# A change to a kernel

A Trainium2 kernel in Tile. Each change is traced through the code before it is run; then its result is given, and at the end why.

## The reference

~~~python
import numpy as np
def setup_inputs():
    batch, n_heads, seq_t, seq_s, channels = 8, 12, 512, 512, 64
    return {
        "x": np.random.randn(batch, n_heads, seq_t, channels).astype(np.float32),
        "y": np.random.randn(batch, n_heads, seq_s, channels).astype(np.float32),
    }
def reference(x: np.ndarray, y: np.ndarray) -> np.ndarray:
    return np.einsum('bhtc,bhsc->bhts', x, y).astype(np.float32)
import numpy as _np_drawn
_drawn = setup_inputs
def setup_inputs():
    _np_drawn.random.seed(105514959)
    return _drawn()
~~~

## The kernel

This version passes the check below.

~~~python
from contextlib import ExitStack
import concourse.bass as bass
import concourse.tile as tile
from concourse import bass_utils, mybir
from concourse._compat import with_exitstack
@with_exitstack
def kernel_body(
    ctx: ExitStack,
    tc: tile.TileContext,
    x: bass.AP,
    y: bass.AP,
    out: bass.AP,
):
    nc = tc.nc
    B, H, T, C = x.shape
    _, _, S, _ = y.shape
    P = 128
    G = 16
    Q = P // G
    R = T // Q
    NG = B * H // G
    NH = 2 * NG
    V = G // 4
    K = 8
    E = R // K
    D = 32
    SLOTS = 5
    N = K * S
    SINGLE = 2 * V - 2
    ALONE = [2, 3, 4, 5]
    SHARED = V * NH - V
    PAIRS = 4
    LATE = 10
    ROUND = [1, 2, 0]
    ROUNDS = [ROUND[n % 3] for n in range(LATE)]
    while len(ROUNDS) < (V * NH - SINGLE) // 2:
        ROUNDS += [PAIRS - 1, *ROUND[LATE % 3:], *ROUND[:LATE % 3]]
    LAST = 2 * ROUNDS[(V * NH - SINGLE) // 2 - 1]
    CUT = [S, 3 * S]
    LEFT = 2 * S
    fp32 = mybir.dt.float32
    bf16 = mybir.dt.bfloat16
    u32 = mybir.dt.uint32
    COPY = mybir.ActivationFunctionType.Copy
    assert C == 2 * D and S == T and R == 2 * D and Q * V == D
    assert N == R * C and NG > 2
    xf, yf, of = (a.rearrange("b h t c -> (b h t c)") for a in (x, y, out))
    xv, yv = (a.rearrange("(g p n) -> g p n", p=P, n=N) for a in (xf, yf))
    ov = of.rearrange("(o u h q n) -> o h q u n", u=2, h=V, q=Q * E, n=N)
    ow = of.rearrange("(o a j q n) -> o j q a n", a=4, j=2, q=Q * E, n=N)
    def buffer(name, width, dtype):
        return nc.alloc_sbuf_tensor(name, [P, width], dtype)[:, :]
    room = buffer("room", 2 * PAIRS * N, fp32)
    pairs = [room[:, 2 * n * N:2 * (n + 1) * N] for n in range(PAIRS)]
    slots = [p[:, j * N:(j + 1) * N] for p in pairs for j in range(2)]
    def spare(g, lo, hi):
        return slots[SLOTS + g - 1][:, lo * N // 4:hi * N // 4]
    spares = range(1, 2 * PAIRS - SLOTS + 1)
    xks = [
        spare(g, 0, 2).bitcast(bf16) if g in spares else buffer(f"xk{g}", R * C, bf16)
        for g in range(NG - 1)
    ]
    ybs = [
        [
            spare(g, 2 + h, 3 + h).bitcast(u32) if g in spares else buffer(f"yb{h}{g}", R // 2 * D, u32)
            for g in range(NG - 1 + h)
        ]
        for h in range(2)
    ]
    xbs = [buffer(f"xb{half}", K * E * D, u32) for half in range(2)]
    xTs = [buffer(f"xT{i}", K * D * E, u32) for i in range(2)]
    yTs = [buffer(f"yT{i}", D * R // 2, u32) for i in range(2)]
    pms = [nc.alloc_psum_tensor(f"pm{i}", [P, 4, S], fp32)[:, :, :] for i in range(2)]
    turns = [(0, 5), (5, 3), (8, 8)]
    engines = {"act": nc.scalar, "dve": nc.vector, "pool": nc.gpsimd, "pe": nc.tensor, "sp": nc.sync}
    sems, ticks, snaps, writer, readers = {}, {}, {}, {}, {}
    known, own = {e: {} for e in engines}, {e: {} for e in engines}
    def need(name, points, told=True):
        best = {}
        for p, v in points:
            if known[name].get(p, 0) < v:
                best[p] = max(best.get(p, 0), v)
        for p, v in list(best.items()):
            if any(snaps[q, w].get(p, 0) >= v for q, w in best.items() if q != p):
                del best[p]
        for p, v in best.items():
            if told:
                engines[name].wait_ge(sems[p], v)
            known[name][p] = v
            for q, w in snaps[p, v].items():
                known[name][q] = max(known[name].get(q, 0), w)
    def promise(name, reads, writes):
        points = [writer[r] for r in (*reads, *writes) if r in writer]
        points += [v for w in writes for v in readers.get(w, ())]
        if name == "pool" and name in ticks:
            points.append((name, ticks[name]))
        return points
    def record(name, p, step, reads, writes, queue=False):
        at = (p, ticks.get(p, 0) + step)
        ticks[p] = at[1]
        if not queue:
            own[name][p] = at[1]
        snaps[at] = {**known[name], **own[name], p: at[1]}
        for r in reads:
            readers.setdefault(r, []).append(at)
        for w in writes:
            writer[w], readers[w] = at, []
    def signal(p):
        if p not in sems:
            sems[p] = nc.alloc_semaphore(p)
        return sems[p]
    def emit(name, make, reads=(), writes=(), dma=None, by=None, step=1):
        need(name, promise(name, reads, writes))
        p = by or name
        if dma is not None:
            p, step = f"dma{dma}", 16
        made = make().then_inc(signal(p), step)
        record(name, p, step, reads, writes, dma is not None)
        return made.ins.name
    late = [f"dma{LAST}", "dmapool"]
    for p in late:
        signal(p)
    loaded = {}
    places = [0, 4, 3, 1, 2, 0, 4, 3, 1, 2, 4, 3]
    first = [0, 1, 2, 4, 0, 1]
    heads = [0, 2, 1, 3]
    held = {
        SLOTS + g - 1: [[("xk", g)], [("yb", h, g, ch) for h in range(2) for ch in range(2)]]
        for g in spares
    }
    in_front = ["dve", "pool", "dve", "act"]
    def copy(name, dst, src, reads, writes, by=None):
        emit(
            name,
            lambda: nc.scalar.activation(dst, src, COPY)
            if name == "act"
            else engines[name].tensor_copy(dst, src),
            reads,
            writes,
            by=by,
        )
    def both(*ids):
        return [("slot", i, pm) for i in ids for pm in range(2)]
    def place(ap, pattern):
        name = ap.tensor.name
        return mybir.PhysicalAccessPattern(
            ap=pattern, offset=ap.offset, dtype=ap.dtype, memref=name, memsetref=f"{name}_set"
        )
    def transfer(name, dst, src, to=None, of=None):
        to = to or dst.ap
        of = of or [src.ap[0], *[[1, 1]] * (len(to) - len(src.ap)), *src.ap[1:]]
        return engines[name].add_instruction(
            mybir.InstDMACopy(
                name=nc.get_next_instruction_name(),
                engine=engines[name].engine,
                ins=[place(src, of)],
                outs=[place(dst, to)],
                mode="Copy",
                cce_op=mybir.AluOpType.bypass,
                queue={"sp": "qSPDynamicHW", "pool": "qPoolDynamic"}[name],
            )
        )
    def load(n):
        i = loaded[n] = places[n]
        return emit(
            "sp",
            lambda: nc.sync.dma_start(slots[i], (yv if n % 2 else xv)[n // 2]),
            writes=both(i),
            dma=i,
        )
    def compress(n):
        i = loaded.pop(n)
        g = n // 2
        if n % 2 == 0:
            xk = g % (NG - 1)
            copy("act", xks[xk], slots[i], both(i), [("xk", xk)])
            return
        ys = slots[i].rearrange("p (r c) -> p r c", c=C)
        for half in range(2):
            b = g % (NG - 1 + half)
            yv2 = ybs[half][b].bitcast(bf16).rearrange("p (j c w) -> p j w c", j=R // 2, w=2)
            for ch in range(2):
                copy(
                    in_front[2 * half + ch] if n < 2 * NG - 1 or ch == 0 else "pool",
                    yv2[ch * 64:(ch + 1) * 64],
                    ys[half * 64:(half + 1) * 64, :, ch * D:(ch + 1) * D].rearrange(
                        "p (j w) c -> p j w c", w=2
                    ),
                    both(i),
                    [("yb", half, b, ch)],
                )
    def mix(i, name, part):
        g, half = divmod(i, 2)
        ch, u = divmod(part, 2)
        lo = half * 64 + u * D
        xk = g % (NG - 1)
        xv2 = xbs[half].bitcast(bf16).rearrange("p (k e c u) -> p k e c u", k=K, e=E, u=2)
        copy(
            name,
            xv2[part * D:(part + 1) * D, :, :, :, u],
            xks[xk].rearrange("p (e k c) -> p k e c", e=E, k=K)[lo:lo + D, :, :, ch * D:(ch + 1) * D],
            [("xk", xk)],
            [("xb", half, part)],
        )
    def transposes(i):
        g, half = divmod(i, 2)
        b = g % (NG - 1 + half)
        emit(
            "dve",
            lambda: nc.vector.transpose(
                xTs[half].rearrange("p (k r e) -> p k e r", k=K, e=E),
                xbs[half].rearrange("p (k e c) -> p k e c", k=K, e=E),
            ),
            [("xb", half, part) for part in range(4)],
            [("xT", half)],
        )
        emit(
            "dve",
            lambda: nc.vector.transpose(
                yTs[half].rearrange("p (r j) -> p j r", r=D),
                ybs[half][b].rearrange("p (j c) -> p j c", c=D),
            ),
            [("yb", half, b, ch) for ch in range(2)],
            [("yT", half)],
            by="made",
            step=V,
        )
    def products(half, h, k):
        xT = xTs[half].bitcast(bf16).rearrange("p (k h m) -> p k h m", k=K, h=V)
        yT = yTs[half].bitcast(bf16)
        for j in range(4):
            last = nc.tensor.matmul(
                pms[k // 4][:, j, :], xT[:, k + j, h, :], yT[:, h * S:(h + 1) * S],
                start=True, stop=True,
            )
        return last
    def all_products():
        with nc.Fori(1, V * NH + 1, 2 * V, engines=[nc.tensor.engine]) as first:
            for half in range(2):
                for j, h in enumerate(heads):
                    at = half * V + j
                    if j == 0:
                        nc.tensor.wait_ge(sems["made"], first + (half * V + V - 1))
                    for p in range(2):
                        nc.tensor.wait_ge(sems[f"free{p}"], first + at)
                        products(half, h, 4 * p).then_inc(signal("pe"), 1)
    def part(name, dst, src, k, reads, dma):
        assert src.ap[0][1] == 2 * k and dst.ap[0][1] == k
        emit(
            name, lambda: transfer(name, dst, src, dst.ap),
            reads=reads, dma=dma,
        )
    def shares(o, s):
        to, mine = ov[o // V, heads[o % V]], slots[s]
        def odd(name, b, e, k, lo, hi):
            p = 4 * e + 32 * b + (32 if e > 7 else 0)
            n = 2 * k
            dst = to[p // 2:p // 2 + n, 1, lo:hi].rearrange("(k i) n -> k i n", i=2)
            part(name, dst, mine[p + 1:p + 2 * n:2, lo:hi], k, both(s), "pool" if name == "pool" else s)
        for b in range(2):
            for e, k in turns:
                odd("pool", b, e, k, 0, N if e else CUT[b])
        for b in range(2):
            odd("sp", b, 0, 4, CUT[b], N - b * LEFT)
    remade = [
        (1, CUT[1], (N - LEFT - CUT[1]) // 3, 4, 13, 3, 0),
        (1, N - LEFT, LEFT, 20, 8, 5, 0),
        (0, CUT[0], (N - CUT[0]) // 8, 4, 0, 8, 0),
    ]
    def lies(e):
        return 4 * e + (32 if e > 7 else 0)
    def again():
        half, h = SHARED // V % 2, heads[SHARED % V]
        xT = xTs[half].bitcast(bf16)
        yT = yTs[half].bitcast(bf16)
        for b, first, width, n, e, k, skip in remade:
            for q in range(4 * k // n - 1, -1, -1):
                begin, end = first + q * width, first + (q + 1) * width
                cuts = sorted({begin, end, *range(begin + (S - skip) % S, end, S), *(c for c in range(0, N, S) if begin < c < end)})
                top = lies(e) + (q + 1) * n
                for lo, hi in zip(cuts, cuts[1:]):
                    stop = (lo // S * V + h) * P + 32 * b + 20
                    at = lo - begin + skip
                    assert at // S == (hi - begin + skip - 1) // S
                    last = nc.tensor.matmul(
                        pms[0][:top, at // S, at % S:at % S + hi - lo],
                        xT[:, stop - top:stop],
                        yT[:, h * S + lo % S:h * S + lo % S + hi - lo], start=True, stop=True,
                    )
        return last
    def rest():
        half = SHARED // V % 2
        to = ov[SHARED // V, heads[SHARED % V]]
        top = lies(16)
        mine = xks[0][:top].bitcast(fp32)[:, :LEFT]
        emit("pe", again, [("xT", half), ("yT", half)], [("pm", 0)])
        copy("dve", mine, pms[0][:top, :LEFT // S].rearrange("p j s -> p (j s)"), [("pm", 0)], [("xk", 0)])
        for b, first, width, n, e, k, skip in sorted(remade, key=lambda r: r[4]):
            row, pieces = 16 * b + 10 - n // 2, 4 * k // n
            dst = to[row:row + n // 2, 1, first:first + pieces * width]
            dst = dst.rearrange("i (k n) -> k i n", k=k) if n == 4 else dst.rearrange("(k i) n -> k i n", k=k)
            p = lies(e)
            part("pool", dst, mine[p + 1:p + 4 * k:2, skip:skip + width], k, [("xk", 0)], "pool")
    def store(o):
        i, j = divmod(o, V)
        if o == SHARED:
            s = 2 * ROUNDS[(o - SINGLE) // 2]
            shares(o, s)
        elif o == SHARED + 1:
            n = ROUNDS[(o - SINGLE) // 2]
            emit(
                "sp", lambda: transfer("sp", ow[i, heads[j - 1]][:, :2], pairs[n][::2]),
                reads=both(2 * n, 2 * n + 1), dma=2 * n,
            )
            emit(
                "sp", lambda: transfer("sp", ov[i, heads[j]][:, 1], slots[2 * n + 1][1::2]),
                reads=both(2 * n + 1), dma=2 * n + 1,
            )
        elif o in ALONE:
            s = first[o]
            emit("sp", lambda: nc.sync.dma_start(ov[i, heads[j]], slots[s]), reads=both(s), dma=s)
        elif o % 2:
            n = first[o] // 2 if o < SINGLE else ROUNDS[(o - SINGLE) // 2]
            emit(
                "sp", lambda: transfer("sp", ow[i, heads[j - 1]], pairs[n]),
                reads=both(2 * n, 2 * n + 1), dma=2 * n,
            )
    def result(o):
        s = first[o] if o < SINGLE else 2 * ROUNDS[(o - SINGLE) // 2] + o % 2
        ot = slots[s].rearrange("p (r s) -> p r s", s=S)
        for k in range(0, K, 4):
            pm = k // 4
            half = o // V % 2
            reads, writes = [("xT", half), ("yT", half)], [("pm", pm)]
            signal("pe")
            need("pe", promise("pe", reads, writes), told=False)
            record("pe", "pe", 1, reads, writes)
            copy(
                "dve" if o == V * NH - 1 else "act", ot[:, k:k + 4, :], pms[pm],
                [("pm", pm)], [("slot", s, pm), *(held[s][pm] if s in held else ())], by=f"free{pm}",
            )
        store(o)
    def prepare(i):
        if i < NH:
            transposes(i)
        if i + 1 < NH:
            for part in range(4):
                mix(i + 1, "dve", part)
    for n in range(SLOTS):
        tc.no_tile_sem_insts.add(load(n))
    tc.close()
    tc.compile()
    for p in range(2):
        nc.scalar.nop().then_inc(signal(f"free{p}"), 1)
        ticks[f"free{p}"] = 1
    for half, name in enumerate(("dve", "pool")):
        emit(
            name,
            lambda: engines[name].memset(xbs[half], 0.0),
            writes=[("xb", half, part) for part in range(4)],
        )
    for n in range(2 * NG):
        if n > 7:
            result(n - 8)
        compress(n)
        mix(n // 4, "pool", n % 4)
        if n == 4:
            transposes(0)
        if n < 5:
            load(n + SLOTS)
        elif n in (6, 8):
            load(n // 2 + 7)
        if n == 9:
            transposes(1)
    prepare(2)
    for o in range(V, V * NH):
        result(o)
        if o % V == V - 1:
            prepare(o // V + 2)
    all_products()
    rest()
    emit("sp", nc.sync.nop)
    for points in ([p for p in sems if p not in late], late):
        need("pool", [(p, ticks[p]) for p in points])
        numbers = [sems[p].num for p in points]
        assert max(numbers) - min(numbers) == len(points) - 1
        nc.gpsimd.sem_clear(range(min(numbers), max(numbers) + 1))
_INS = ['x', 'y']
_OUTS = [((8, 12, 512, 512), 'float32')]
def kernel(**inputs):
    import numpy as _np
    import concourse.bacc as _bacc
    import concourse.tile as _tile
    from concourse import mybir as _mybir
    from concourse.bass_utils import run_bass_kernel_spmd as _run
    nc = _bacc.Bacc("TRN2", target_bir_lowering=False, num_devices=1)
    arrays, args = {}, []
    for name in _INS:
        a = _np.ascontiguousarray(inputs[name])
        if a.dtype.kind in "iu":
            a = a.astype(_np.int64)
        arrays[f"in_{name}_dram"] = a
        args.append(nc.dram_tensor(f"in_{name}_dram", a.shape, _mybir.dt.from_np(a.dtype), kind="ExternalInput").ap())
    for i, (shape, dtype) in enumerate(_OUTS):
        dt = _mybir.dt.from_np(_np.dtype(dtype))
        args.append(nc.dram_tensor(f"out_{i}_dram", shape, dt, kind="ExternalOutput").ap())
    with _tile.TileContext(nc) as tc:
        kernel_body(tc, *args)
    r = _run(nc, [arrays], core_ids=[0])
    got = tuple(r.results[0][f"out_{i}_dram"] for i in range(len(_OUTS)))
    return got[0]
~~~

## The check

Each version is built for the chip and then run in the instruction-level simulator with its race detector on. The run must end, and the outputs must be finite and agree with the reference within bounds. A version can fail by a data race, a semaphore race, a deadlock, NaN or inf, wrong values, a read of memory that it has not written, or a refusal by the build. The simulator fills memory that was never written with NaN and refuses most reads of bytes that still belong to an earlier tile. Tile gives a tile its slot at its first write; tiles of one tag take their slots in the order in which the code first writes them, while other ready work may be reordered; a deadlock over slots is found when the kernel is built. The race detector takes semaphore waits and drains, with what follows from them, as order. Queue order serves between TensorE's matmuls and transposes, except in the row-tile case below; on another engine it does not order a compute instruction's write after an earlier compute instruction's read, whatever the distance. It also counts as data races, when nothing orders them, two engines on one PSUM bank and 32-partition quadrant, reads included; two matmuls from different row tiles of one tiling mode into one bank and quadrant; and two Pool instructions in which different Q7 cores both read or both write the same 16 partitions, the cores being counted from each operand's start partition. A wait on an engine's compute instruction covers its earlier compute instructions. Most reads of SBUF or PSUM bytes last written under another tensor's name are refused, padding included.

## Change 1, to the kernel above

~~~diff
--- before.py
+++ after.py
@@ -36,7 +36,6 @@
     while len(ROUNDS) < (V * NH - SINGLE) // 2:
         ROUNDS += [PAIRS - 1, *ROUND[LATE % 3:], *ROUND[:LATE % 3]]
     LAST = 2 * ROUNDS[(V * NH - SINGLE) // 2 - 1]
-    CUT = [S, 3 * S]
     LEFT = 2 * S
     fp32 = mybir.dt.float32
     bf16 = mybir.dt.bfloat16
@@ -71,6 +70,7 @@
     xTs = [buffer(f"xT{i}", K * D * E, u32) for i in range(2)]
     yTs = [buffer(f"yT{i}", D * R // 2, u32) for i in range(2)]
     pms = [nc.alloc_psum_tensor(f"pm{i}", [P, 4, S], fp32)[:, :, :] for i in range(2)]
+    passed = buffer("passed", 16, u32)
     turns = [(0, 5), (5, 3), (8, 8)]
     engines = {"act": nc.scalar, "dve": nc.vector, "pool": nc.gpsimd, "pe": nc.tensor, "sp": nc.sync}
     sems, ticks, snaps, writer, readers = {}, {}, {}, {}, {}
@@ -123,7 +123,7 @@
     loaded = {}
     places = [0, 4, 3, 1, 2, 0, 4, 3, 1, 2, 4, 3]
     first = [0, 1, 2, 4, 0, 1]
-    heads = [0, 2, 1, 3]
+    heads = [1, 3, 0, 2]
     held = {
         SLOTS + g - 1: [[("xk", g)], [("yb", h, g, ch) for h in range(2) for ch in range(2)]]
         for g in spares
@@ -252,20 +252,26 @@
         )
     def shares(o, s):
         to, mine = ov[o // V, heads[o % V]], slots[s]
-        def odd(name, b, e, k, lo, hi):
+        def odd(name, b, e, k, hi=N):
             p = 4 * e + 32 * b + (32 if e > 7 else 0)
             n = 2 * k
-            dst = to[p // 2:p // 2 + n, 1, lo:hi].rearrange("(k i) n -> k i n", i=2)
-            part(name, dst, mine[p + 1:p + 2 * n:2, lo:hi], k, both(s), "pool" if name == "pool" else s)
+            dst = to[p // 2:p // 2 + n, 1, :hi].rearrange("(k i) n -> k i n", i=2)
+            part(name, dst, mine[p + 1:p + 2 * n:2, :hi], k, both(s), "pool" if name == "pool" else s)
         for b in range(2):
             for e, k in turns:
-                odd("pool", b, e, k, 0, N if e else CUT[b])
+                if e:
+                    odd("pool", b, e, k)
+                else:
+                    emit(
+                        "pool", lambda: transfer("pool", passed[:2 * k], xbs[0][:2 * k, :16]),
+                        [("xb", 0, 0)], ["passed"], "pool",
+                    )
         for b in range(2):
-            odd("sp", b, 0, 4, CUT[b], N - b * LEFT)
+            odd("sp", b, 0, 4, N - b * LEFT)
     remade = [
-        (1, CUT[1], (N - LEFT - CUT[1]) // 3, 4, 13, 3, 0),
+        (1, 0, (N - LEFT) // 3, 4, 13, 3, 0),
         (1, N - LEFT, LEFT, 20, 8, 5, 0),
-        (0, CUT[0], (N - CUT[0]) // 8, 4, 0, 8, 0),
+        (0, 0, N // 8, 4, 0, 8, 0),
     ]
     def lies(e):
         return 4 * e + (32 if e > 7 else 0)
~~~

### Trace

1. The diff, in order.
 - `CUT` is removed.
 - `passed = buffer("passed", 16, u32)` adds an SBUF tensor of 64 bytes per partition.
 - `heads` becomes `[1, 3, 0, 2]`. This touches output head indices, `xT`/`yT` slices and the `ow` index.
 - `shares` drops the Pool stores for `e == 0` and adds a Pool DMA from `xbs[0]` to `passed` on `dmapool`. The SP shares now start at column 0.
 - `remade` starts at column 0, with widths 1024, 1024 and 512. This touches `pms[0]`, `xks[0]` and the final stores.

2. Constants: NG=6, NH=12, V=4, K=8, E=8, N=4096, S=512, SINGLE=6, SHARED=44, LEFT=1024. `CUT` was `[512, 1536]`. Its printed uses were in `odd`, its calls and `remade`, and all of them are rewritten, so no name is left undefined.

3. Space, in bytes per partition:
 - `room` 131072
 - `xk0` and `xk4` 16384
 - five separate `yb` buffers 20480
 - `xbs` 16384
 - `xTs` 16384
 - `yTs` 8192

 The total is 208896, and 208960 with `passed`. The Trainium skill's SBUF page gives about 208 KiB usable. It fits by about 3,900 bytes.

4. Does `heads` break `ow[i, heads[j - 1]]`, whose dimension `j` has size 2? Stores use j=1 and j=3, giving `heads[0]`=1 and `heads[2]`=0, both legal. Index 1 selects a*2+1 = 1, 3, 5, 7, which is (u0,h1), (u0,h3), (u1,h1), (u1,h3). The slots of that pair hold `heads[0]`=1 and `heads[1]`=3. For j=3 the heads are 0 and 2 under index 0. `all_products` enumerates the same list. Values agree.

5. Do the recomputed matmuls slice in range? For o=44, half=1 and h=1. `stop = (lo // S * V + h) * P + 32 * b + 20`.
 - First entry, b=1, q=2, top=84+12=96. Its lo is 2048 and 2560, so k is 4 and 5.
 - First entry, q=0, lo=0: stop=128+52=180, top=88, start 92.
 - Third entry, b=0, q=0, lo=0: stop=148, top=4. At q=7: lo=3584, stop=29*128+20=3732, top=32.

 All starts are positive and all stops lie below 4096. With the former h=0, b=0, lo=0 the stop would be only 20, so the new head gives the room needed.

6. Do PSUM rows survive later writes? Tops run 96, 92, 88, then 84, then 32, 28, ..., 4, each writing from row 0. Rows 84 to 95 hold three pieces of 1024 columns, rows 64 to 83 hold the n=20 piece, and rows 0 to 31 hold eight pieces of 512 columns in bank 0. Every top is lower than the last, so each kept strip stays above later writes. Each matmul has `start=True` and one bank; `at` is 0 or 512. Rows 0 to 95 of both banks are written before the copy to `xks[0]`, so nothing unwritten is read.

7. Is the output covered exactly once? With b=0, SP writes rows 0 to 7 of u=1 for columns 0..4096; the third entry gives row 8, two rows, all columns. With b=1, SP writes rows 16 to 23 for 0..3072; the first entry writes rows 24 and 25 for 0..3072; the second writes rows 16 to 25 for 3072..4096. The other turns start at rows 10 and 32 for b=0, 26 and 48 for b=1. No overlap and no hole. The shapes satisfy `part`: 16 partitions with k=8, 6 with k=3, 10 with k=5.

8. Are the new DMA's source bytes written and settled? `xbs[0]` is memset by DVE in full. `("xb", 0, 0)` was last written by `mix(10)` on DVE in `prepare(9)`, at o=31. No later mix uses half 0 after i=10. The read list supplies that DVE point, and the source and destination are both 10 partitions of 16 u32. The read is ordered.

9. What does the destination `passed` cause? The loop `for b in range(2): for e, k in turns:` issues on Pool with these counts on `dmapool`:
 - b=0, e=0: `passed`, tick 16; `record` sets `writer["passed"] = ("dmapool", 16)`.
 - b=0, e=5: store, tick 32.
 - b=0, e=8: store, tick 48.
 - b=1, e=0: `passed` again.

 At the fourth, `promise` includes `writer[r]` for the write, the point `("dmapool", 16)`.

10. Could `need` drop that point? `known["pool"]` has no `dmapool` entry: no earlier line makes Pool wait on it, and with `queue=True`, `own` is not advanced. The pruning needs another point whose snapshot contains `dmapool`. The others are the DVE mix and Pool's last engine tick, both recorded before the first `dmapool` DMA. So `nc.gpsimd.wait_ge(dmapool, 16)` is emitted.

11. Which increments can satisfy that wait? Three DMAs totalling 48 have been issued on `dmapool` with no wait between them. The second and third emits bring only act and Pool points: their reads are `both(s)` and they write nothing tracked. The Trainium skill's DMA page says two DMAs in flight sharing a semaphore let a wait on an early multiple pass before the earlier DMA has landed, and that DMAs through one engine or queue are not ordered. So 16 can be met by the increment of the e=5 or e=8 store. The wait does not identify the first copy.

12. Does the prior code hold another such mid-count wait? Slot semaphores carry one outstanding DMA when a later reuse waits on them. The several DMAs on `dma{LAST}` and `dmapool` at the end were waited on only at the full `ticks[p]`, which any order of increments reaches only when all are done. The wait at 16 is the first partial one. As a consequence, both copies into `passed` may also overlap as unordered writes.

13. Weighing: values, slices, PSUM order, coverage and space close. The fault sits in the repeated write to `passed`, whose ordering wait is on a semaphore with three DMAs in flight. It is present on every schedule as an ambiguous wait; the overlap of the two small writes is only its consequence. The forecast is a semaphore race. The remaining doubt is whether the detector takes Pool DMAs on one queue as completing in order.

Verdict before the run: it fails with a semaphore race (chance of passing: 14 in 100).

### Result

The version failed with a semaphore race.

~~~text
SemaphoreRace: Pool (I-552) waits for semaphore $101 dmapool >= 16, which can be met by Pool (I-547) (incremented it to 16) and also by Pool (I-550) (incremented it to 48): on hardware the wait may pass after either.
~~~

## Trying a fix

Steps 9 to 11 found it. Pool's I-552 waits for dmapool >= 16 before the second copy into `passed`; I-547 is the first copy and I-550 the third DMA, which reached 48. Separate destinations, tracked separately, remove the overlap and the wait together.

~~~diff
--- before.py
+++ after.py
@@ -71,5 +71,5 @@
     yTs = [buffer(f"yT{i}", D * R // 2, u32) for i in range(2)]
     pms = [nc.alloc_psum_tensor(f"pm{i}", [P, 4, S], fp32)[:, :, :] for i in range(2)]
-    passed = buffer("passed", 16, u32)
+    passed = buffer("passed", 2 * 16, u32)
     turns = [(0, 5), (5, 3), (8, 8)]
     engines = {"act": nc.scalar, "dve": nc.vector, "pool": nc.gpsimd, "pe": nc.tensor, "sp": nc.sync}
@@ -264,6 +264,7 @@
                 else:
                     emit(
-                        "pool", lambda: transfer("pool", passed[:2 * k], xbs[0][:2 * k, :16]),
-                        [("xb", 0, 0)], ["passed"], "pool",
+                        "pool",
+                        lambda: transfer("pool", passed[:2 * k, 16 * b:16 * (b + 1)], xbs[0][:2 * k, :16]),
+                        [("xb", 0, 0)], [("passed", b)], "pool",
                     )
         for b in range(2):
~~~

Each `b` now writes its own 16 columns under its own key, so `promise` finds no earlier dmapool writer and emits no partial wait. The remaining dmapool wait is at the full final count. SBUF grows by 64 bytes to 209024 per partition, under about 208 KiB. Both copies only read `xbs[0]`, which has no later writer. A second fault in the shifted heads or the longer recomputed strips is the main remaining risk. Chance of passing: 88 in 100.

The patched version passed the check.

The run confirms that two destinations with their own keys end the race, and the second fault that the forecast feared did not show; the patched version was not run on a chip. The patch cures the fault and adds no order: both small copies stay, no wait on `dmapool` stands between them, and 64 more bytes per partition are spent. The wider buffer and the split write are needed together. The key per `b` is what removes the wait; the split keeps the two unordered writes off the same bytes.

## Why change 1 failed

The message states the deciding rule: a wait that a later increment can meet as well as the one it counts is a semaphore race. Among DMAs that share one semaphore, an increment that it did not count is safe only when ordered after the wait or after the counted increments; Pool's later DMAs were ordered after neither.

Before the change, Pool DMAs tracked no writes and nothing they read was written again, so `dmapool` was waited on only at its full count.

On a chip the early pass is possible, but outputs should not suffer (not run): `passed` is never read, and both copies take the same settled `xbs[0]` bytes.

The trace in hindsight. Steps 9 to 11 decided it, and their surviving point is the wait that the run refused. Step 12 is false in "several DMAs on `dma{LAST}`": `ROUNDS[20]` is 0, so that is dma0, with one closing store (o=47). The several are on dma4 (`ROUNDS[19]` is 2): two shares and the pair store. Step 5's "so the new head gives the room needed" does not follow from stop 20, where top is 4 and the start 16; the needy case is b=1, lo=0: 52 - 88 = -36 under h=0. The overlap of the two copies named in step 12 is gone from the patched version, whose halves are disjoint. Step 2 errs in a detail without effect: `CUT` was used in the calls of `odd` and in `remade`, not inside `odd`. Step 11's "no wait between them" is true only of waits on `dmapool`: the e=5 store first waits for ScalarE's copies into slot 4 (`both(s)`), which orders nothing after the first copy. Step 13's doubt about Pool DMAs completing in order is settled against it.

To carry over. When a change adds a tracked destination to DMAs that share one semaphore, check whether any later access of that key makes the bookkeeping wait on a mid-count value, and then that every increment the wait does not count is ordered after the wait or after the increments that it counts.
